# A change to a kernel

A Trainium2 kernel in raw Bass. Each change is traced through the code before it is run; then its result is given, and at the end why.

## The inputs

From the reference program:

~~~python
D_MODEL = 1024
BATCH = 1
SEQ = 512
DEPTH = 1
N_HEADS = 8
HEAD_DIM = 64
V_DIM = 2 * HEAD_DIM
QK_WIDTH = N_HEADS * 2 * HEAD_DIM
ATTN_WIDTH = N_HEADS * V_DIM
Q_BLOCK = 128
SSM_WIDTH = D_MODEL // 2
SSM_GROUP = 16
SSM_GROUPS = SSM_WIDTH // SSM_GROUP
SSM_STATE = 64
DT_MIN = 1e-3
DT_MAX = 1e-1
D_FF = 4 * D_MODEL
N_BUCKETS = 32
MAX_DISTANCE = 128
EPS = 1e-6
IN_WIDTH = 2 * QK_WIDTH + ATTN_WIDTH + SSM_WIDTH + 2 * D_MODEL
SPLITS = [QK_WIDTH, 2 * QK_WIDTH, 2 * QK_WIDTH + ATTN_WIDTH,
          2 * QK_WIDTH + ATTN_WIDTH + SSM_WIDTH,
          2 * QK_WIDTH + ATTN_WIDTH + SSM_WIDTH + D_MODEL]
kernel_name = 'hybrid_diffattn_s5_gated_block'
~~~

The reference program's inputs, by name, type and shape:

~~~text
x: float32 [1, 512, 1024]
g_mix: float32 [1, 1024]
w_in: float32 [1, 1024, 5632]
lambda_q1: float32 [1, 64]
lambda_k1: float32 [1, 64]
lambda_q2: float32 [1, 64]
lambda_k2: float32 [1, 64]
subln_g: float32 [1, 128]
rel_bias: float32 [32, 8]
ssm_a_re: float32 [1, 32, 64]
ssm_a_im: float32 [1, 32, 64]
ssm_log_dt: float32 [1, 32]
ssm_b_re: float32 [1, 32, 64, 16]
ssm_b_im: float32 [1, 32, 64, 16]
ssm_c_re: float32 [1, 32, 16, 64]
ssm_c_im: float32 [1, 32, 16, 64]
ssm_d: float32 [1, 512]
w_glu: float32 [1, 512, 2048]
w_out: float32 [1, 1024, 1024]
g_mlp: float32 [1, 1024]
w1: float32 [1, 1024, 4096]
w2: float32 [1, 4096, 1024]
g_final: float32 [1024]
~~~

## The kernel

This version passes the check below. Parts that the changes do not touch are left out, as marked.

~~~python
import math
from contextlib import ExitStack
import numpy as np
import concourse.bass as bass
from concourse import mybir
from concourse.alu_op_type import AluOpType as ALU
ACT = mybir.ActivationFunctionType
F32 = mybir.dt.float32
F32R = mybir.dt.float32r
P = 128
SEQ, D_MODEL = 512, 1024
N_HEADS, HEAD_DIM, V_DIM = 8, 64, 128
SSM_WIDTH, SSM_GROUP, SSM_GROUPS, SSM_STATE = 512, 16, 32, 64
D_FF = 4096
N_BUCKETS, MAX_DISTANCE = 32, 128
EPS = 1e-6
LAM_INIT = 0.8 - 0.6 * math.exp(-0.3 * 0)
MASKED = -1e30
TOK = SEQ // P
KT = D_MODEL // P
UT = SSM_WIDTH // P
PAIRS = SSM_GROUPS // 2
CHUNK = 8
CHUNKS = SEQ // CHUNK
TAPS = 2 * CHUNK - 1
BIAS_W = 640
SKEW = 32
BLOCKS = N_HEADS * TOK
RING = 4
U_SSM, U_V, U_GA, U_QK, U_GS, U_GLU, U_OUT, U_MLP = 0, 4, 12, 20, 36, 44, 52, 60
U_BT, U_TAPS, U_DRIVE = 10, 13, 15
CHUNKS_FF, UPS, TILES = 4, 8, 4
PRODUCTS = 7
STEPS = UPS + 2 * PRODUCTS
N_UNITS = U_MLP + STEPS * CHUNKS_FF
A11, A12, A22, S1, S2, S3, S4 = range(7)
ORDER = (A11, A12, S2, S1, S3, S4, A22)
# ... lines 38 to 44 stand in the diff
    exact = N_BUCKETS // 2
    large = exact + (np.log(np.maximum(n, 1).astype(np.float32) / np.float32(exact)).astype(np.float32)
                     / np.float32(math.log(MAX_DISTANCE / exact)) * np.float32(N_BUCKETS - exact)).astype(np.int32)
    bucket = np.where(n < exact, n, np.minimum(large, N_BUCKETS - 1))
    return ((bucket[None, :] == np.arange(N_BUCKETS)[:, None]) & (rel >= 0)[None, :]).astype(np.float32)
def build(nc, x, g_mix, w_in, lambda_q1, lambda_k1, lambda_q2, lambda_k2, subln_g, rel_bias,
          ssm_a_re, ssm_a_im, ssm_log_dt, ssm_b_re, ssm_b_im, ssm_c_re, ssm_c_im, ssm_d,
          w_glu, w_out, g_mlp, w1, w2, g_final, onehot, out):
    ctx = ExitStack()
    base = (nc.sbuf_base + 63) // 64 * 64
    at = {"next": base}
    def sb(name, shape, dt=F32, offset=None):
        size = 4 * int(np.prod(shape[1:]))
        if offset is None:
            offset = at["next"]
            at["next"] += (size + 31) // 32 * 32
        at[name] = offset
        return nc.alloc_sbuf_tensor_at(name, list(shape), dt, offset=offset)
    def sem(name):
        return ctx.enter_context(nc.semaphore(name))
    ident = sb("ident", [P, P])
    hT_hi = sb("hT_hi", [P, KT, SEQ], F32R)
    hT_lo = sb("hT_lo", [P, KT, SEQ], F32R)
    raw = sb("raw", [P, RING, 1024])
    w_hi = sb("w_hi", [P, RING, 1024], F32R)
    w_lo = sb("w_lo", [P, RING, 1024], F32R)
    mixA = sb("mixA", [P, TOK, D_MODEL])
    V = sb("V", [P, TOK, D_MODEL])
    u_sb = sb("u_sb", [P, TOK, SSM_WIDTH])
# ... lines 74 to 77 left out
    S = sb("S", [P, 2, PAIRS, CHUNKS])
    qT = sb("qT", [P, 2, SEQ])
    kT = sb("kT", [P, 2, SEQ])
    bias = sb("bias", [P, 2, SEQ])
    Pm = sb("Pm", [P, 2, 2, SEQ])
# ... lines 83 to 89 left out
    cols = sb("cols", [P, 2 * KT + UT])
# ... lines 91 to 98 left out
    sums = sb("sums", [P, 2, 2])
# ... lines 100 to 106 left out
    pt = at["qT"]
    prm = sb("prm", [PAIRS, 20, P], offset=pt)
    b_nat = sb("b_nat", [P, 2, PAIRS, SSM_GROUP], offset=pt + 10240)
    c_nat = sb("c_nat", [P, 2, UT, 2, SSM_STATE], offset=pt + 12288)
# ... lines 111 to 113 left out
    cols_nat = sb("cols_nat", [2 * KT + UT, P], offset=pt + 23552)
# ... lines 115 to 118 left out
    lamv = sb("lamv", [P, 2, 2, HEAD_DIM], offset=at["BT"])
# ... lines 120 to 127 left out
    taps = sb("taps", [P, UT, TAPS * SSM_GROUP], offset=at["S"])
# ... lines 129 to 137 left out
    yg = sb("yg", [P, UT, SEQ], offset=at["CL"])
    mixS = sb("mixS", [P, TOK, D_MODEL], offset=at["V"])
    gT_hi = sb("gT_hi", [P, UT, SEQ], F32R, offset=at["qT"])
    gT_lo = sb("gT_lo", [P, UT, SEQ], F32R, offset=at["bias"])
    zt = sb("zt", [P, 2, SEQ], offset=at["Pm"] + 4096)
# ... lines 143 to 157 left out
    ps = ctx.enter_context(nc.psum_tensor("ps", [P, 8, 512], F32))
    g1_col, g2_col, d_col = cols[:, 0:KT], cols[:, KT:2 * KT], cols[:, 2 * KT:2 * KT + UT]
# ... lines 160 to 163 left out
    x_in = [sem(f"x_in{t}") for t in range(TOK)]; cols_in = sem("cols_in"); x_again = sem("x_again")
    out_stored = sem("out_stored")
    raw2_in = [sem(f"raw2_in{i}") for i in range(RING)]
    diag_set = sem("diag_set"); rstd_spread = sem("rstd_spread"); rows_rstd_set = sem("rows_rstd_set")
    f_sum = sem("f_sum"); w_sum = sem("w_sum"); plus_done = sem("plus_done"); whole_set = sem("whole_set"); p1_joined = sem("p1_joined"); p6_joined = sem("p6_joined")
    c12_joined = sem("c12_joined"); p7_joined = sem("p7_joined"); c22_joined = sem("c22_joined"); c21_joined = sem("c21_joined")
    consts_in = sem("consts_in"); prm_in = sem("prm_in"); gfin_in = sem("gfin_in")
    frow_out = sem("frow_out"); frow_done = sem("frow_done"); frow_mm = sem("frow_mm")
    bias_in = [sem(f"bias_in{i}") for i in range(2)]
    raw_in = [sem(f"raw_in{i}") for i in range(RING)]
    w_hi_done = sem("w_hi_done"); w_lo_done = sem("w_lo_done"); unit_used = sem("unit_used")
    ident_set = sem("ident_set"); tiles_set = sem("tiles_set")
    x_squared = sem("x_squared"); x_sq = sem("x_sq"); ms_sum = sem("ms_sum")
    scale_ready = sem("scale_ready"); x_rt = sem("x_rt"); x_rstd = sem("x_rstd"); x_scaled = sem("x_scaled")
    turned = sem("turned"); hT_hi_done = sem("hT_hi_done"); hT_lo_done = sem("hT_lo_done")
    u_ready = sem("u_ready"); u_copied = sem("u_copied")
    nat_ready = sem("nat_ready"); nat_copied = sem("nat_copied"); nat_added = sem("nat_added")
    gates_done = sem("gates_done"); zt_used = sem("zt_used")
    cols_turned = sem("cols_turned"); cols_copied = sem("cols_copied")
    prep = sem("prep"); lam_dots = sem("lam_dots"); args_ready = sem("args_ready")
    prm_ready = sem("prm_ready"); prm_copied = sem("prm_copied"); prep_act = sem("prep_act")
    prm_turned = sem("prm_turned")
    bb_done = sem("bb_done"); bb_spread = sem("bb_spread"); spread_set = sem("spread_set"); c_turned = sem("c_turned"); c_packed = sem("c_packed")
    u_stored = sem("u_stored"); u_loaded = sem("u_loaded"); u_paired = sem("u_paired"); ut_turned = sem("ut_turned"); ut_copied = sem("ut_copied")
    BL_done = sem("BL_done"); bt_turned = sem("bt_turned"); bt_copied = sem("bt_copied"); CL_done = sem("CL_done")
    taps_mm = sem("taps_mm"); taps_set = sem("taps_set"); taps_stored = sem("taps_stored"); toep_in = sem("toep_in")
    drive_mm = sem("drive_mm"); drive_read = sem("drive_read"); states_done = sem("states_done")
    CL_kept = sem("CL_kept"); CL_crossed = sem("CL_crossed"); S_turned = sem("S_turned")
    y_mm = sem("y_mm"); y_copied = sem("y_copied"); y_stored = sem("y_stored"); y_loaded = sem("y_loaded"); y_ordered = sem("y_ordered")
# ... lines 193 to 199 stand in the diff
    f_relu = sem("f_relu"); f_hi_done = sem("f_hi_done")
    f_sq = sem("f_sq"); f_lo_done = sem("f_lo_done"); out_ready = sem("out_ready"); gained = sem("gained")
    rows_gained = sem("rows_gained"); last_gained = sem("last_gained"); row2_ready = sem("row2_ready"); out_ready_hi = sem("out_ready_hi")
    block = ctx.enter_context(nc.Block())
    def col_unit(w, c0):
        return w[:, c0:c0 + P].rearrange("(k p) n -> p k n", p=P)
    def row_unit(w, r0, c0):
        return w[r0:r0 + 2 * P, c0:c0 + 512].rearrange("(k p) n -> p k n", p=P)
    def unit_source(u):
        if u < U_V:
            return row_unit(w_in, 256 * u, COL_U)
        if u < U_GA:
            return row_unit(w_in, 256 * ((u - U_V) % 4), COL_V + 512 * ((u - U_V) // 4))
        if u < U_QK:
            return row_unit(w_in, 256 * ((u - U_GA) % 4), COL_GA + 512 * ((u - U_GA) // 4))
        if u < U_GS:
            return col_unit(w_in, ((u - U_QK) % 2) * COL_K + P * ((u - U_QK) // 2))
        if u < U_GLU:
            return row_unit(w_in, 256 * ((u - U_GS) % 4), COL_GS + 512 * ((u - U_GS) // 4))
        if u < U_OUT:
            c = (u - U_GLU) // 2
            return row_unit(w_glu, 256 * ((u - U_GLU) % 2), (1 - c % 2) * D_MODEL + 512 * (c // 2))
        if u < U_MLP:
            return row_unit(w_out, 256 * ((u - U_OUT) % 4), 512 * ((u - U_OUT) // 4))
    NATS = 3 * 12
    def up_source(c, n):
        c0 = 1024 * c + P * n
        return w1[:, c0:c0 + P].rearrange("(k p) n -> p k n", p=P)
    def down_source(c, m):
        x, y = ((0, 0), (0, 1), (1, 1), (1, 0))[m // 2]
        r0 = 1024 * c + 512 * (m % 2)
        rows = w2[r0:r0 + 512, 512 * y:512 * y + 512].rearrange("(k x p) n -> x p k n", x=2, p=P)
        return rows[x]
# ... lines 233 to 242 left out
    def up_unit(c, n):
        return U_MLP + STEPS * c + n
    def turn_of(c, j):
        return 7 - j if c == LAST_FF and j in (3, 4) else j
    def product_unit(c, j, i):
        return U_MLP + STEPS * c + UPS + 2 * turn_of(c, j) + i
    def product_raw(j, i):
        return (raw_slot(i), raw_slot(6 + i), raw_slot(i), T1_w[:, i, :], raw_slot(2 + i), raw_slot(4 + i),
                raw_slot(6 + i))[j]
    def up_bank(c, n):
        return (6, 7, 0, 1, 6, 7, 6, 7)[n] if c == 0 else 6 + n % 2
    def product_bank(c, j, t):
        if c == LAST_FF and j >= 5:
            return 2 * (j - 5) + t
        return (0, 6, 2, 6, 4, 6, 6)[j] + t
    def product_done(eng, c, j, t):
        if t == 0:
            eng.wait_ge(nat_ready, NATS + PRODUCTS * c + turn_of(c, j) + 1)
        else:
            eng.wait_ge(unit_used, product_unit(c, j, 1) + 1)
    def last_unit(c):
        if c < 2:
            return U_V + 4 * c + 3
        if c < 4:
            return U_GA + 4 * (c - 2) + 3
        if c < 6:
            return U_GS + 4 * (c - 4) + 3
        if c < 10:
            return U_GLU + 2 * (c - 6) + 1
# ... lines 272 to 281 stand in the diff
        return (5, 6, 7, 4)[k]
    def turn_bank(g, k):
        if g == 2 and k >= 4:
            return k - 4
        return (B_T + k) % 8 if g == 0 else B_T + k % 4
    def wait_rows(eng, c, t):
        if t < TOK - 1:
            eng.wait_ge(nat_ready, (TOK - 1) * c + t + 1)
        else:
            eng.wait_ge(unit_used, last_unit(c) + 1)
    @block.sync
    def _(sp):
        for t in range(TOK):
            sp.dma_start(mixA[:, t, :], x[0, P * t:P * t + P, :]).then_inc(x_in[t], 16)
        def load_raw(u):
            if u >= RING:
                sp.wait_ge(w_lo_done, u - RING + 1)
            dst = raw[:, u % RING, :]
            src = unit_source(u)
            sp.dma_start(dst.rearrange("p (k n) -> p k n", k=src.shape[1]), src).then_inc(raw_in[u % RING], 16)
        def load_bias(h):
            if h >= 2:
                sp.wait_ge(score_read, 2 * TOK * (h - 1))
            else:
                sp.wait_ge(taps_mm, 1)
                sp.wait_ge(frow_done, 16)
            for p0 in range(0, P, SKEW):
                src = bass.AP(frow_dram.tensor, h * SKEW * BIAS_W + P - 1 - p0, [[BIAS_W - 1, SKEW], [1, SEQ]])
                sp.dma_start(bias[p0:p0 + SKEW, h % 2, :], src).then_inc(bias_in[h % 2], 16)
# ... lines 311 to 316 left out
        for src, dst in ((bass.AP(subln_g.tensor, 0, [[0, P], [1, V_DIM]]), gsub[:, :]),
                         (bass.AP(lambda_q1.tensor, 0, [[0, P], [1, HEAD_DIM]]), lamv[:, 0, 0, :]),
                         (bass.AP(lambda_k1.tensor, 0, [[0, P], [1, HEAD_DIM]]), lamv[:, 0, 1, :]),
                         (bass.AP(lambda_q2.tensor, 0, [[0, P], [1, HEAD_DIM]]), lamv[:, 1, 0, :]),
                         (bass.AP(lambda_k2.tensor, 0, [[0, P], [1, HEAD_DIM]]), lamv[:, 1, 1, :]),
# ... lines 322 to 335 left out
        def store_taps():
            sp.wait_ge(taps_set, 2 * UT)
# ... lines 338 to 355 left out
        def move_y():
            sp.wait_ge(y_copied, UT)
# ... lines 358 to 364 left out
        for u in range(RING, U_MLP):
# ... lines 366 to 385 left out
            if u == U_OUT:
                sp.wait_ge(y_mm, UT)
# ... lines 388 to 393 left out
        for c in range(CHUNKS_FF):
            for n in range(UPS):
                if c == 0 and n < RING:
                    sp.wait_ge(w_lo_done, U_MLP + n - RING + 1)
                elif c == 0:
                    sp.wait_ge(y_turned, UT)
# ... lines 400 to 417 left out
    def half_cols(t, which):
        h = last_half(t) if which else 1 - last_half(t)
        return slice(512 * h, 512 * h + 512)
# ... lines 421 to 462 left out
    def _(act):
# ... lines 464 to 478 left out
        nc.scalar.activation(cols[:, :], ps[:, turn_bank(0, KT - 1), 0:2 * KT + UT],
# ... lines 480 to 511 left out
        for t in range(TOK):
# ... lines 513 to 516 left out
            nc.scalar.activation(u_sb[:, t, :].rearrange("p (g i h) -> p i g h", g=2, i=PAIRS),
                                 ps[:, B_S + t, :].rearrange("p (i g h) -> p i g h", g=2, i=PAIRS),
# ... lines 519 to 521 left out
        def copy_c():
            for ri in range(2):
                act.wait_ge(c_turned, ri + 1)
                for g2 in range(2):
                    rows = slice(64 * g2, 64 * g2 + 64)
                    src = ps[rows, 4 + ri, :].rearrange("p (t j g h) -> p (t j) g h", t=UT, g=2, h=SSM_GROUP)
                    nc.scalar.activation(c_pk[rows, ri, :, :], src[:, :, g2, :], ACT.Identity).then_inc(c_packed, 1)
        def copy_ut():
            for n in range(UT):
# ... lines 531 to 533 left out
        def keep_cl():
            act.wait_ge(CL_done, 2)
            for g2 in range(2):
                rows = slice(64 * g2, 64 * g2 + 64)
                nc.scalar.activation(CLx[rows, g2, :, :], CL[rows, g2, :, 1:CHUNK + 1, :].rearrange("p i t h -> p i (t h)"),
                                     ACT.Identity).then_inc(CL_kept, 1)
        def copy_bt(ri):
            for n in range(UT):
                act.wait_ge(bt_turned, UT * ri + n + 1)
                nc.scalar.activation(BT[:, 4 * n:4 * n + 4, ri, :],
                                     ps[:, B_S + n, :].rearrange("p (i s) -> p i s", i=4),
                                     ACT.Identity).then_inc(bt_copied, 1)
        for u in range(U_V, U_QK):
# ... lines 547 to 560 left out
            if last:
                for t in range(TOK):
# ... lines 563 to 566 left out
                    else:
                        if c == 2:
                            act.wait_ge(bt_turned, 2 * UT)
                        nc.scalar.activation(mixA[:, t, 512 * (c - 2):512 * (c - 1)], ps[:, t, :], ACT.Tanh,
                                             scale=0.5).then_inc(nat_copied, 1)
        def copy_qk(v):
            act.wait_ge(unit_used, U_QK + v + 1)
            h = v // 2
            if h >= 2:
                act.wait_ge(score_ready, TOK * (h - 1))
# ... lines 577 to 579 left out
            dst = (qT, kT)[v % 2][:, h % 2, :]
            nc.scalar.activation(dst, ps[:, qk_bank(v), :], ACT.Identity,
                                 scale=(HEAD_DIM ** -0.5 if v % 2 == 0 else 1.0)).then_inc(qk_copied, 1)
        def exps(n):
            L = P * (n % TOK + 1)
            act.wait_ge(nmax_ready, n + 1)
            for m in range(2):
                nc.scalar.activation(Pm[:, n % 2, m, 0:L], Pm[:, n % 2, m, 0:L], ACT.Exp,
                                     bias=nmx[:, n % 2, m:m + 1],
                                     accum_out=sums[:, n % 2, m:m + 1]).then_inc(exp_done, 1)
        def copy_wT(n):
            L = P * (n % TOK + 1)
            act.wait_ge(wT_ready, n + 1)
            if n >= 2:
                act.wait_ge(pv_done, n - 1)
            nc.scalar.activation(wT[:, n % 2, 0:L], ps[:, B_WT, 0:L], ACT.Identity).then_inc(wT_copied, 1)
        def copy_y(b):
            act.wait_ge(y_mm, b + 1)
            nc.scalar.activation(y_sb[:, :, 4 * b:4 * b + 4, :].rearrange("p t i h -> p i t h"),
                                 ps[:, B_Y, :].rearrange("p (i t h) -> p i t h", i=4, t=CHUNK),
                                 ACT.Identity).then_inc(y_copied, 1)
        def square_o(h):
            act.wait_ge(pv_done, TOK * (h + 1))
            for i in range(TOK):
                n = TOK * h + i
                if n >= 1:
                    act.wait_ge(o_squared, n)
                nc.scalar.activation(osq[:, :], ps[:, B_O, P * i:P * i + P], ACT.Square,
                                     scale=rinv[:, n % 8, 0:1],
                                     accum_out=ssq[:, i, h:h + 1]).then_inc(o_squared, 1)
        def gate_tanh(c, t):
            wait_rows(act, c, t)
            nc.scalar.activation(mixS[:, t, 512 * (c - 4):512 * (c - 3)], ps[:, gate_bank(c, t), :], ACT.Tanh,
                                 scale=0.5).then_inc(nat_copied, 1)
        copy_qk(0)
        split_hi(U_QK + 2)
# ... lines 616 to 621 stand in the diff
                split_hi(U_QK + 3)
            if i == 0 and h >= 1:
                square_o(h - 1)
            if h < N_HEADS - 1:
                split_hi(U_QK + 2 * (h + 1) + i // 2 + 2)
                if a == BLOCKS - 6:
                    split_hi(U_GS + 2)
                copy_wT(a)
                copy_qk(2 * (h + 1) + i // 2)
                if a == BLOCKS - 6:
                    split_hi(U_GS + 3)
                copy_wT(a + 1)
            else:
                gate_tanh(4, i)
                copy_wT(a)
                if i == 2:
                    split_hi(U_GS + 4)
# ... lines 639 to 646 stand in the diff
                             scale=1.0 / V_DIM).then_inc(rsub_step, 1)
        for u in range(U_GS + 4, U_GLU):
            split_hi(u + 2)
            if u == U_GS + 4:
                for k in range(UT):
                    act.wait_ge(y_turned, k + 1)
                    nc.scalar.activation(yg[:, k, :], ps[:, turn_y_bank(k), :],
                                         ACT.Gelu_apprx_tanh).then_inc(gelu_done, 1)
                for k in range(UT):
                    act.wait_ge(gelu_done, k + 1)
                    nc.scalar.activation(gT_hi[:, k, :], yg[:, k, :], ACT.Identity).then_inc(gT_hi_done, 1)
        for t in range(TOK):
            gate_tanh(5, t)
        for u in range(U_GLU, U_OUT):
            split_hi(u + 2)
            c = 6 + (u - U_GLU) // 2
            if u == U_GLU + 6:
                for k in range(0, 4):
                    turn_hi(1, k, None)
            if (u - U_GLU) % 4 == 1:
                for t in range(TOK):
                    n = TOK * ((c - 6) // 2) + t
                    wait_rows(act, c, t)
                    if n >= 2:
                        act.wait_ge(zt_used, n - 1)
                    nc.scalar.activation(zt[:, n % 2, :], ps[:, t, :], ACT.Tanh, scale=0.5).then_inc(nat_copied, 1)
        for u in range(U_OUT, U_MLP):
            split_hi(u + 2)
# ... lines 675 to 794 left out
    def _(dve):
# ... lines 796 to 954 left out
        for ri in range(2):
            for g2 in range(2):
                rows, cols = slice(64 * g2, 64 * g2 + 64), slice(16 * g2, 16 * g2 + 16)
                TS(bbd[rows, ri, :, cols], Bb[rows, ri, :, :], 1.0, None, ALU.mult).then_inc(bb_spread, 1)
        split_lo()
        dve.wait_ge(c_packed, 4)
        dve.wait_ge(ut_turned, UT)
# ... lines 962 to 1026 left out
        TS(taps[:, :, own:], ps[:, B_S, :].rearrange("p (b n) -> p b n", b=UT), 1.0, None, ALU.mult).then_inc(taps_set, UT)
        dve.wait_ge(taps_set, UT)
        for b in range(UT):
# ... lines 1030 to 1036 left out
        in_re = ps[:, B_S:B_S + 2, :].rearrange("p b n -> p (b n)")
        in_im = ps[:, B_S + 2:B_S + 4, :].rearrange("p b n -> p (b n)")
# ... lines 1039 to 1046 left out
        link(TT(t[2], t[2], t[3], ALU.subtract))
        settle()
        for k in range(2):
            link(nc.vector.tensor_tensor_scan(t[2 * k + 1], decay[:, :, :].rearrange(flat), t[2 * k], 0.0,
                                              ALU.mult, ALU.add))
        split_lo()
        settle()
        link(TT(t[0], t[1], er, ALU.mult))
        link(TT(t[2], t[3], ei, ALU.mult))
        dve.wait_ge(taps_stored, 16)
        link(nc.vector.memset(S[:, :, :, 0:1], 0.0))
        settle()
        link(TT(t[1], t[1], ei, ALU.mult))
        link(TT(t[3], t[3], er, ALU.mult))
        def chunks(ap):
            return ap.rearrange("p (i c) -> p i c", c=CHUNKS)[:, :, 0:CHUNKS - 1]
        TT(S[:, 0, :, 1:], chunks(t[0]), chunks(t[2]), ALU.subtract).then_inc(states_done, 1)
        settle()
        TT(S[:, 1, :, 1:], chunks(t[1]), chunks(t[3]), ALU.add).then_inc(states_done, 1)
        def gate_a(c):
            for t in range(TOK):
                dve.wait_ge(nat_copied, TOK * (2 + c) + t + 1)
                g = mixA[:, t, 512 * c:512 * c + 512].rearrange("p (h v) -> p h v", v=V_DIM)
                STT(out=g, in0=g, scalar=1.0, in1=gsub[:, :].unsqueeze(1).to_broadcast([P, 4, V_DIM]),
                    op0=ALU.add, op1=ALU.mult).then_inc(gates_done, 1)
        split_lo_to(U_QK + 2)
        gate_a(0)
        split_lo_to(U_QK + 3)
        gate_a(1)
# ... lines 1076 to 1088 stand in the diff
            TS(nmx[:, n % 2, :], mx[:, n % 2, :], -1.0, None, ALU.mult).then_inc(nmax_ready, 1)
        def post(n):
            L = P * (n % TOK + 1)
            dve.wait_ge(exp_done, 2 * n + 2)
            nc.vector.reciprocal(rinv[:, n % 8, :], sums[:, n % 2, :]).then_inc(att_step, 1)
            dve.wait_ge(att_step, 3 * n + 1)
            STT(out=cfac[:, n % 2, :], in0=rinv[:, n % 8, 1:2], scalar=sums[:, n % 2, 0:1], in1=nlam[:, 0:1],
                op0=ALU.mult, op1=ALU.mult).then_inc(att_step, 1)
            dve.wait_ge(att_step, 3 * n + 2)
            STT(out=Pm[:, n % 2, 0, 0:L], in0=Pm[:, n % 2, 1, 0:L], scalar=cfac[:, n % 2, :],
                in1=Pm[:, n % 2, 0, 0:L], op0=ALU.mult, op1=ALU.add).then_inc(att_step, 1)
        def gate_o(h):
            dve.wait_ge(o_squared, TOK * (h + 1))
            for i in range(TOK):
                n = TOK * h + i
                g = mixA[:, i, V_DIM * h:V_DIM * h + V_DIM]
                STT(out=g, in0=ps[:, B_O, P * i:P * i + P], scalar=rinv[:, n % 8, 0:1], in1=g,
                    op0=ALU.mult, op1=ALU.mult).then_inc(o_gated, 1)
        dve.wait_ge(gates_done, 2 * TOK)
        for a in range(0, BLOCKS, 2):
            h, i = a // TOK, a % TOK
            pre(a)
            pre(a + 1)
            post(a)
            post(a + 1)
            if h < N_HEADS - 1:
                split_lo_to(U_QK + 2 * (h + 1) + i // 2 + 3)
            if a == BLOCKS - 6:
                split_lo_to(U_GS + 4)
            if a == BLOCKS - 2:
# ... lines 1119 to 1129 left out
        for k in range(UT):
# ... lines 1131 to 1134 left out
        for half in range(2):
            cols = slice(512 * half, 512 * half + 512)
# ... lines 1137 to 1157 left out
            dve.wait_ge(o_gated, BLOCKS)
            for t in range(TOK):
                dve.wait_ge(nat_added, TOK * half + t + 1)
                for h in range(4 * half, 4 * half + 4):
                    hc = slice(V_DIM * h, V_DIM * h + V_DIM)
# ... lines 1163 to 1169 left out
        def add_chunk(c, index):
            for t in range(TOK):
                wait_rows(dve, c, t)
                cols = slice(512 * (c % 2), 512 * (c % 2) + 512)
# ... lines 1174 to 1196 left out
        def f_lo(c, n):
            q, b = n // 2, (n // 2) % 2
            if n % 2 == 0:
                op, src = slice(A11, A11 + 1), fs[:, b, 0:1, 0:256]
            else:
                op, src = slice(A12, A22 + 1), fs[:, b, 1, :].rearrange("p (a t) -> p a t", a=2)
# ... lines 1203 to 1237 left out
        def plus(c, j, t, row, side, before):
            product_done(dve, c, j, t)
            dve.wait_ge(plus_done, max(0, before))
            cols = slice(512 * side, 512 * side + 512)
# ... lines 1242 to 1386 left out
    def _(pe):
# ... lines 1388 to 1391 left out
        def col_mm(u, bank, ks):
            for k in ks:
                c = slice(P * k, P * k + P)
                mm = mm3(ps[:, bank, :], w_hi[:, u % RING, c], w_lo[:, u % RING, c],
                         hT_hi[:, k, :], hT_lo[:, k, :], k == 0, k == KT - 1)
            return mm
        def row_unit_mm(u, c, r, n_rows, hi, lo, ready, per_row, tiles=range(TOK)):
            if 0 in tiles:
                pe.wait_ge(w_lo_done, u + 1)
            for t in tiles:
                if r == 0:
                    nat_free(c, t)
                for k2 in range(2):
                    k = 2 * r + k2
                    if t == 0 and ready is not None:
                        pe.wait_ge(ready, per_row + k + 1)
                    wc = slice(512 * k2, 512 * k2 + 512)
                    tc_ = slice(P * t, P * t + P)
                    mm = mm3(ps[:, t, :], hi[:, k, tc_], lo[:, k, tc_], w_hi[:, u % RING, wc],
                             w_lo[:, u % RING, wc], r == 0 and k2 == 0, r == n_rows - 1 and k2 == 1)
                if r == n_rows - 1 and t < TOK - 1:
                    mm.then_inc(nat_ready, 1)
            if TOK - 1 in tiles:
                unit_done(mm)
        def unit_done(mm):
            mm.then_inc(unit_used, 1)
        COPIED = {0: 0, 1: 1, 2: 2, 3: 3, 4: 4, 5: 5, 6: 6, 8: 7}
        ADDED = {7: 0, 9: 1, 10: 2, 11: 3}
        def nat_free(c, t):
            if c == 0:
                pe.wait_ge(hT_lo_done, KT)
            elif c == 4:
# ... lines 1424 to 1430 stand in the diff
                if t < B_WT:
                    pe.wait_ge(score_read, 2 * BLOCKS)
                elif t == B_WT:
                    pe.wait_ge(wT_copied, BLOCKS)
                else:
                    pe.wait_ge(o_gated, BLOCKS)
            elif c - 1 in COPIED:
                pe.wait_ge(nat_copied, TOK * COPIED[c - 1] + t + 1)
            else:
                pe.wait_ge(nat_added, TOK * ADDED[c - 1] + t + 1)
        def turn(g, ks, src, ready, count):
            pe.wait_ge(ready, count)
            for k in ks:
                if k >= 4:
                    pe.wait_ge(hT_lo_done, KT * g + k - 3)
                elif g == 1:
                    pe.wait_ge(qk_copied, 2 * N_HEADS)
                    pe.wait_ge(nat_copied, 5 * TOK)
                    pe.wait_ge(gelu_done, UT)
                elif g == 2:
                    pe.wait_ge(hT_lo_done, 2 * KT)
                for t in range(TOK):
                    mm = nc.tensor.transpose(ps[:, turn_bank(g, k), P * t:P * t + P], src[:, t, P * k:P * k + P],
                                             ident[:, :])
                mm.then_inc(turned, 1)
        def turn_x(t, k):
            return nc.tensor.transpose(ps[:, turn_bank(0, k), P * t:P * t + P], mixA[:, t, P * k:P * k + P],
                                       ident[:, :])
        pe.wait_ge(ident_set, 2)
        for t in range(TOK):
# ... lines 1461 to 1465 left out
            if t == 0:
                pe.wait_ge(cols_in, 16 * N_COLS)
                nc.tensor.transpose(ps[:, turn_bank(0, KT - 1), 0:2 * KT + UT], cols_nat[:, :],
                                    ident[0:2 * KT + UT, 0:2 * KT + UT]).then_inc(cols_turned, 1)
# ... lines 1470 to 1473 left out
        for u in range(U_SSM, U_V):
            pe.wait_ge(w_lo_done, u + 1)
            for t in range(TOK):
                if u == U_SSM:
                    pe.wait_ge(hT_lo_done, t + 1)
                for k in (2 * u, 2 * u + 1):
                    if t == 0:
                        pe.wait_ge(hT_lo_done, k + 1)
                    tc_, wc = slice(P * t, P * t + P), slice(512 * (k % 2), 512 * (k % 2) + 512)
                    mm = mm3(ps[:, B_S + t, :], hT_hi[:, k, tc_], hT_lo[:, k, tc_], w_hi[:, u, wc], w_lo[:, u, wc],
# ... lines 1484 to 1486 left out
                elif u == U_V - 1:
# ... lines 1488 to 1501 left out
        def turn_c():
            for ri in range(2):
# ... lines 1504 to 1507 left out
                for ut in range(UT):
# ... lines 1509 to 1511 left out
        def turn_u():
            pe.wait_ge(u_paired, 1)
            for n in range(UT):
                if n == 0:
                    pe.wait_ge(frow_out, 2)
                elif n == 1:
# ... lines 1518 to 1524 left out
        def turn_bl(ri):
            pe.wait_ge(BL_done, ri + 1)
            for n in range(UT):
                if ri:
                    pe.wait_ge(bt_copied, n + 1)
                else:
                    pe.wait_ge(ut_copied, UT)
                for j in range(4):
                    mm = nc.tensor.transpose(ps[:, B_S + n, P * j:P * j + P],
                                             BL[:, 4 * n + j, ri, :, :].rearrange("p t h -> p (t h)"), ident[:, :])
                mm.then_inc(bt_turned, 1)
        def kernel_taps():
            pe.wait_ge(bb_spread, 4)
            pe.wait_ge(CL_done, 2)
            pe.wait_ge(bt_copied, UT + 1)
            for i in range(PAIRS):
                q, b = i % 4, i // 4
                for ri in range(2):
                    mm = nc.tensor.matmul(ps[32 * q:32 * q + 32, B_S, P * b:P * b + P], bbd[:, ri, i, :],
                                          CL[:, ri, i, 0:CHUNK, :].rearrange("p t h -> p (t h)"),
                                          start=(ri == 0), stop=(ri == 1), tile_position=(0, 32 * q))
            mm.then_inc(taps_mm, 1)
        def drive():
            pe.wait_ge(bt_copied, 2 * UT)
            pe.wait_ge(taps_set, 1)
            for ri in range(2):
                for i in range(PAIRS):
                    for g2 in range(2):
                        half = slice(64 * g2, 64 * g2 + 64)
                        mm = nc.tensor.matmul(ps[half, B_S + 2 * ri + i // 8, 64 * (i % 8):64 * (i % 8) + 64],
                                              BT[:, i, ri, half], UTc[:, i, half], start=True, stop=True,
                                              tile_position=(0, 64 * g2))
                mm.then_inc(drive_mm, 1)
        def readouts(b):
            if b == 0:
                pe.wait_ge(S_turned, 64)
# ... lines 1561 to 1568 stand in the diff
                    nc.tensor.matmul(ps[half, B_Y, P * (i % 4):P * (i % 4) + P], UTc[:, i, half],
                                     toep[:, 2 * i + g2, :], start=True, stop=False, tile_position=(0, 64 * g2))
                for g2 in range(2):
                    half = slice(64 * g2, 64 * g2 + 64)
                    mm = nc.tensor.matmul(ps[half, B_Y, P * (i % 4):P * (i % 4) + P], Sx[:, g2, i, :],
                                          CLx[:, g2, i, :], start=False, stop=True, tile_position=(0, 64 * g2))
            mm.then_inc(y_mm, 1)
        def turn_y():
# ... lines 1577 to 1583 stand in the diff
                for t in range(TOK):
                    rows = y_rows[:, t, 4 * k:4 * k + 4, :, :].rearrange("p i g h -> p (i g h)")
                    mm = nc.tensor.transpose(ps[:, turn_y_bank(k), P * t:P * t + P], rows, ident[:, :])
                mm.then_inc(y_turned, 1)
        for u in range(U_V, U_QK):
            row_unit_mm(u, (u - U_V) // 4, (u - U_V) % 4, 4, hT_hi, hT_lo, None, 0)
            if u == U_V:
                turn_prm()
                bias_row()
            if u == U_V + 1:
                turn_c()
            if u == U_V + 3:
                turn_u()
            if u == U_BT:
                turn_bl(0)
            if u == U_BT + 1:
                turn_bl(1)
            if u == U_TAPS:
                kernel_taps()
            if u == U_DRIVE:
                drive()
        def qk_part(v, ks):
            u = U_QK + v
            if ks[0] == 0:
                pe.wait_ge(w_lo_done, u + 1)
                if v == 1:
                    pe.wait_ge(nat_copied, 3 * TOK + 1)
                elif v:
                    pe.wait_ge(qk_copied, 1 if v == 2 else v)
                else:
                    pe.wait_ge(drive_read, 4)
            mm = col_mm(u, qk_bank(v), ks)
            if ks[-1] == KT - 1:
# ... lines 1617 to 1635 stand in the diff
                pe.wait_ge(wT_copied, n)
            for j in range(n % TOK + 1):
                mm = nc.tensor.transpose(ps[:, B_WT, P * j:P * j + P], Pm[:, n % 2, 0, P * j:P * j + P],
                                         ident[:, :])
            mm.then_inc(wT_ready, 1)
        def pv(n):
            h, i = n // TOK, n % TOK
            pe.wait_ge(wT_copied, n + 1)
            if i == 0 and h:
                pe.wait_ge(o_gated, TOK * h)
            for j in range(i + 1):
# ... lines 1647 to 1655 stand in the diff
                    k = 2 * r + k2
                    tc_, wc = slice(P * t, P * t + P), slice(512 * k2, 512 * k2 + 512)
                    mm = mm3(ps[:, gate_bank(4, t), :], hT_hi[:, k, tc_], hT_lo[:, k, tc_], w_hi[:, u % RING, wc],
# ... lines 1659 to 1683 stand in the diff
        for j in range(2):
            row_unit_mm(U_GS + 4, 5, 0, 4, hT_hi, hT_lo, None, 0, range(j, j + 1))
            pv(BLOCKS - 2 + j)
        turn_y()
        for u in range(U_GS + 4, U_GLU):
            row_unit_mm(u, 5, u - U_GS - 4, 4, hT_hi, hT_lo, None, 0, range(2, TOK) if u == U_GS + 4 else range(TOK))
        for u in range(U_GLU, U_OUT):
            n = u - U_GLU
            row_unit_mm(u, 6 + n // 2, n % 2, 2, gT_hi, gT_lo, gT_lo_done, 0)
            if n == 5:
                turn(1, range(0, 4), mixA, mixed_done, 16)
        for u in range(U_OUT, U_MLP):
            n = u - U_OUT
            if n == 1:
                row_unit_mm(u, 10, 1, 4, hT_hi, hT_lo, hT_lo_done, KT, range(0, 2))
                turn(1, range(4, 8), mixA, mixed_done, 32)
                row_unit_mm(u, 10, 1, 4, hT_hi, hT_lo, hT_lo_done, KT, range(2, TOK))
            else:
                row_unit_mm(u, 10 + n // 4, n % 4, 4, hT_hi, hT_lo, hT_lo_done, KT)
            if n == 6:
                turn(2, range(0, 4), x2, nat_added, 3 * TOK)
        def spread_rstd():
            pe.wait_ge(diag_set, 1 + TOK)
            for t in range(TOK):
                mm = nc.tensor.matmul(ps[:, 2, P * t:P * t + P], ones[:, :], diag[:, t, :], start=True, stop=True)
            mm.then_inc(rstd_spread, 1)
        def up(c, n):
            u, bank = up_unit(c, n), up_bank(c, n)
# ... lines 1712 to 1714 left out
            elif c == 0:
                pe.wait_ge(f_relu, (0, 0, 0, 0, 1, 2, 5, 6)[n])
            elif n < 2:
# ... lines 1718 to 1720 left out
            for k in range(KT):
# ... lines 1722 to 1725 left out
                w = slice(P * k, P * k + P)
                mm = mm3(ps[:, bank, :], w_hi[:, u % RING, w], w_lo[:, u % RING, w], hT_hi[:, k, :], hT_lo[:, k, :],
                         k == 0, k == KT - 1)
            unit_done(mm)
        def product(c, j):
# ... lines 1731 to 1733 left out
            for t in range(2):
                bank, rows = product_bank(c, j, t), slice(P * t, P * t + P)
                if c == 0 and j in (0, 2, 4):
                    if j == 0:
                        pe.wait_ge(f_relu, 3 + t)
                    elif j == 2:
# ... lines 1740 to 1744 left out
                elif j == 3:
                    pe.wait_ge(plus_done, PLUS * c + 1 + t)
                elif j == 5 and c < LAST_FF:
                    pe.wait_ge(plus_done, PLUS * c + 4 + 2 * t)
                elif j == 5:
                    pe.wait_ge(p1_joined, t + 1)
                    pe.wait_ge(whole_set, t + 1)
                elif j == 6 and c < LAST_FF:
                    pe.wait_ge(plus_done, PLUS * c + 7 + t)
                elif j == 6:
                    pe.wait_ge(p6_joined, t + 1)
                for i in range(2):
# ... lines 1757 to 1759 left out
                    for k2 in range(2):
                        q, w = 2 * i + k2, slice(512 * k2, 512 * k2 + 512)
# ... lines 1762 to 1765 left out
                        mm = mm3(ps[:, bank, :], fa_hi[:, op, q, rows], fa_lo[:, op, q, rows],
# ... lines 1767 to 1797 left out
~~~

## The check

Each version is built for the chip and then run in the instruction-level simulator with its race detector on. The run must end, and the outputs must be finite and agree with the reference within bounds. A version can fail by a data race, a semaphore race, a deadlock, NaN or inf, wrong values, a read of memory that it has not written, or a refusal by the build. The simulator fills memory that was never written with NaN and refuses most reads of bytes that still belong to an earlier tile. The race detector takes semaphore waits and drains, with what follows from them, as order. Queue order serves between TensorE's matmuls and transposes, except in the row-tile case below; on another engine it does not order a compute instruction's write after an earlier compute instruction's read, whatever the distance. It also counts as data races, when nothing orders them, two engines on one PSUM bank and 32-partition quadrant, reads included; two matmuls from different row tiles of one tiling mode into one bank and quadrant; and two Pool instructions in which different Q7 cores both read or both write the same 16 partitions, the cores being counted from each operand's start partition. A wait on an engine's compute instruction covers its earlier compute instructions. Most reads of SBUF or PSUM bytes last written under another tensor's name are refused, padding included.

## Change 1, to the kernel above

~~~diff
--- before.py
+++ after.py
@@ -38,7 +38,7 @@
 PLUS = 10
 LAST_FF = CHUNKS_FF - 1
 COL_Q, COL_K, COL_V, COL_U, COL_GA, COL_GS = 0, 1024, 2048, 3072, 3584, 4608
-B_SCORE, B_WT, B_O, B_QK, B_Y, B_S, B_T = 0, 2, 3, 4, 7, 4, 4
+B_SCORE, B_WT, B_O, B_QK, B_GATE, B_Y, B_S, B_T = 0, 2, 3, 4, 5, 7, 4, 4
 def bucket_onehot():
     rel = SEQ - 1 - np.arange(BIAS_W)
     n = np.maximum(rel, 0)
@@ -193,7 +193,7 @@
     y_turned = sem("y_turned"); gelu_done = sem("gelu_done")
     gT_hi_done = sem("gT_hi_done"); gT_lo_done = sem("gT_lo_done")
     qk_copied = sem("qk_copied")
-    score_ready = sem("score_ready"); score_read = sem("score_read"); nmax_ready = sem("nmax_ready")
+    score_ready = sem("score_ready"); first_map = sem("first_map"); score_read = sem("score_read"); nmax_ready = sem("nmax_ready")
     exp_done = sem("exp_done"); att_step = sem("att_step"); wT_ready = sem("wT_ready")
     wT_copied = sem("wT_copied"); pv_done = sem("pv_done"); o_squared = sem("o_squared")
     o_gated = sem("o_gated"); rsub_step = sem("rsub_step"); mixed_done = sem("mixed_done")
@@ -272,10 +272,15 @@
         return U_OUT + 4 * (c - 10) + 3
     def qk_bank(v):
         return B_SCORE if v == 1 else B_QK
-    def score_bank(n, m):
-        return (B_SCORE, 5)[n % 2] + m
+    SCORE_ORDER = ((1, 0), (2, 1), (2, 0), (1, 1), (0, 0), (0, 1), (3, 0), (3, 1))
+    def score_place(n, m):
+        i = n % TOK
+        bank, c0 = ((B_SCORE + m, 0), (5, 256 * m), (B_SCORE + m, P), (6 + m, 0))[i]
+        return ps[:, bank, c0:c0 + P * (i + 1)]
+    def scores_needed(n):
+        return TOK * (n // TOK) + (3, 1, 3, 4)[n % TOK]
     def gate_bank(c, t):
-        return (B_QK, B_Y)[t % 2] if c == 4 else t
+        return (B_QK, B_GATE)[t % 2] if c == 4 else t
     def ut_bank(n):
         return (6, 7, 4, 5)[n]
     def turn_y_bank(k):
@@ -616,6 +621,8 @@
         copy_qk(1)
         for a in range(0, BLOCKS, 2):
             h, i = a // TOK, a % TOK
+            if i == 0 and 1 <= h <= UT:
+                copy_y(h - 1)
             exps(a)
             exps(a + 1)
             if a == 0:
@@ -639,8 +646,6 @@
                     split_hi(U_GS + 5)
                 gate_tanh(4, i + 1)
                 copy_wT(a + 1)
-            if i == 0 and 1 <= h <= UT:
-                copy_y(h - 1)
         square_o(N_HEADS - 1)
         act.wait_ge(o_squared, BLOCKS)
         nc.scalar.activation(ssq[:, :, :], ssq[:, :, :], ACT.Sqrt, bias=eps_t[:, :],
@@ -1076,13 +1081,13 @@
         def pre(n):
             h, i = n // TOK, n % TOK
             L = P * (i + 1)
-            dve.wait_ge(score_ready, n + 1)
+            dve.wait_ge(score_ready, scores_needed(n))
             dve.wait_ge(bias_in[h % 2], 16 * (P // SKEW) * (h // 2 + 1))
             if n >= 2:
                 dve.wait_ge(wT_ready, n - 1)
             for m in range(2):
                 nc.vector.tensor_tensor_reduce(
-                    out=Pm[:, n % 2, m, 0:L], in0=ps[:, score_bank(n, m), 0:L],
+                    out=Pm[:, n % 2, m, 0:L], in0=score_place(n, m),
                     in1=bias[:, h % 2, SEQ - L:SEQ], scale=1.0, scalar=-3e38,
                     op0=ALU.add, op1=ALU.max, accum_out=mx[:, n % 2, m:m + 1]).then_inc(score_read, 1)
             dve.wait_ge(score_read, 2 * n + 2)
@@ -1424,7 +1429,7 @@
                 if t == 0:
                     pe.wait_ge(qk_copied, 2 * N_HEADS)
                 elif t == 1:
-                    pe.wait_ge(y_copied, UT)
+                    pe.wait_ge(score_read, 2 * (BLOCKS - 2))
                 else:
                     pe.wait_ge(nat_copied, TOK * c + t - 1)
             elif c == 5:
@@ -1561,8 +1566,7 @@
                 pe.wait_ge(CL_kept, 2)
                 pe.wait_ge(CL_crossed, 32)
                 pe.wait_ge(toep_in, 16 * CHUNK)
-            if b:
-                pe.wait_ge(y_copied, b)
+            pe.wait_ge(score_read, 2 * TOK * (b + 1))
             for i in range(4 * b, 4 * b + 4):
                 for g2 in range(2):
                     half = slice(64 * g2, 64 * g2 + 64)
@@ -1577,7 +1581,7 @@
             pe.wait_ge(y_ordered, TOK)
             pe.wait_ge(y_copied, UT)
             for k in range(UT):
-                if turn_y_bank(k) in (B_QK, B_Y):
+                if turn_y_bank(k) in (B_QK, B_GATE):
                     pe.wait_ge(nat_copied, 5 * TOK)
                 else:
                     pe.wait_ge(score_read, 2 * BLOCKS)
@@ -1617,19 +1621,25 @@
                 unit_done(mm)
         for v in range(2):
             qk_part(v, range(KT))
-        def scores(n):
-            h, i = n // TOK, n % TOK
-            L = P * (i + 1)
+        def scores(h):
             pe.wait_ge(qk_copied, 2 * h + 2)
-            if n < 2:
+            if h == 0:
                 pe.wait_ge(nat_copied, 4 * TOK)
             else:
-                pe.wait_ge(score_read, 2 * n - 2)
-            for m in range(2):
+                pe.wait_ge(score_read, 2 * TOK * h)
+            for i, m in SCORE_ORDER:
+                L = P * (i + 1)
+                if (i, m) == (1, 1):
+                    pe.wait_ge(first_map, h + 1)
+                if (i, m) == (TOK - 1, 0) and 1 <= h <= UT:
+                    pe.wait_ge(y_copied, h)
                 rows = slice(HEAD_DIM * m, HEAD_DIM * m + HEAD_DIM)
-                mm = nc.tensor.matmul(ps[:, score_bank(n, m), 0:L], qT[rows, h % 2, P * i:P * i + P],
+                mm = nc.tensor.matmul(score_place(TOK * h + i, m), qT[rows, h % 2, P * i:P * i + P],
                                       kT[rows, h % 2, 0:L], start=True, stop=True)
-            mm.then_inc(score_ready, 1)
+                if (i, m) == (1, 0):
+                    mm.then_inc(first_map, 1)
+                elif m == 1 and i != 2:
+                    mm.then_inc(score_ready, 2 if i == 0 else 1)
         def turn_w(n):
             pe.wait_ge(att_step, 3 * n + 3)
             if n:
@@ -1647,9 +1657,10 @@
                 mm = nc.tensor.matmul(ps[:, B_O, P * i:P * i + P], wT[:, n % 2, P * j:P * j + P],
                                       V[:, j, V_DIM * h:V_DIM * h + V_DIM], start=(j == 0), stop=(j == i))
             mm.then_inc(pv_done, 1)
-        def gate_tile(t):
-            nat_free(4, t)
-            for r in range(4):
+        def gate_tile(t, rs):
+            if rs[0] == 0:
+                nat_free(4, t)
+            for r in rs:
                 u = U_GS + r
                 pe.wait_ge(w_lo_done, u + 1)
                 for k2 in range(2):
@@ -1659,25 +1670,34 @@
                              w_lo[:, u % RING, wc], k == 0, k == KT - 1)
                 if t == TOK - 1:
                     unit_done(mm)
-            if t < TOK - 1:
+            if t < TOK - 1 and rs[-1] == 3:
                 mm.then_inc(nat_ready, 1)
         for a in range(0, BLOCKS, 2):
             h, i = a // TOK, a % TOK
-            if a and i == 0:
+            if a:
                 pv(a - 2)
             if a == 0:
                 qk_part(2, range(0, 2))
-            scores(a)
-            scores(a + 1)
-            if a and i:
-                pv(a - 2)
-            if a:
-                pv(a - 1)
+            if i == 0:
+                scores(h)
+                if a:
+                    pv(a - 1)
             for j in range(2):
                 if h == N_HEADS - 1:
-                    gate_tile(i + j)
+                    gate_tile(i + j, range(0, 1))
+                    if i and j == 0:
+                        pv(a - 1)
+                    gate_tile(i + j, range(1, 4))
                 else:
-                    qk_part(2 * (h + 1) + i // 2, (range(2, 6), range(6, 8))[j] if a == 0 else range(4 * j, 4 * j + 4))
+                    v = 2 * (h + 1) + i // 2
+                    if a == 0:
+                        qk_part(v, (range(2, 6), range(6, 8))[j])
+                    elif i and j == 0:
+                        qk_part(v, range(0, 2))
+                        pv(a - 1)
+                        qk_part(v, range(2, 4))
+                    else:
+                        qk_part(v, range(4 * j, 4 * j + 4))
                 turn_w(a + j)
             if i == 2 and h < UT:
                 readouts(h)
~~~

### Trace

1. Hunks in order.
 - Constants: adds B_GATE = 5; B_Y stays 7.
 - Semaphores: adds `first_map`.
 - `score_bank` becomes `SCORE_ORDER`, `score_place` and `scores_needed`; scores use banks 0, 1, 5, 6, 7. `gate_bank(4, t)` becomes 4 or 5.
 - ACT: `copy_y(h - 1)` moves from the end of a trip to its start.
 - DVE `pre`: new `score_ready` count, new in0.
 - `nat_free(4, 1)`: waits `score_read` 60 instead of `y_copied`.
 - `readouts`: waits `score_read` 8(b+1) instead of `y_copied` b.
 - `turn_y`: bank test uses B_GATE.
 - PE `scores` handles a whole head; `gate_tile` takes `rs`; the loop moves `pv(a - 2)` and `pv(a - 1)` and splits `qk_part`.

2. Places. i=0: banks 0/1, columns 0:128. i=1: bank 5, columns 0:256 and 256:512. i=2: banks 0/1, columns 128:512. i=3: banks 6/7, columns 0:512. No overlap inside a head, and each fits a 2 KiB bank. Widths equal L, so in0 matches `bias[:, h % 2, SEQ - L:SEQ]`. The PE writes PSUM and DVE takes one PSUM input, both legal.

3. Does `start=True` on a shared bank damage an older score? The Trainium skill's PSUM page says the flag clears the bits of the bank, not its data. Every score is one matmul with start and stop, so nothing accumulates later. Closed.

4. Row tiles. m=0 reads partitions 0:64 and m=1 reads 64:128, so they are different row tiles. Bank 0 gets (2,0) and (0,0), both m=0. Bank 1 gets (2,1) and (0,1), both m=1. Banks 6 and 7 get one each. Bank 5 gets (1,0) then (1,1), which is the hazard. `if (i, m) == (1, 1): pe.wait_ge(first_map, h + 1)` stands before (1,1), and (1,0) increments `first_map` on its own matmul, issued earlier. The semaphore orders the pair. Between heads, (1,1) of h-1 and (1,0) of h are separated by `score_read` 8h, which DVE reaches only after waiting on `score_ready`. Closed.

5. Counts. In SCORE_ORDER: (1,0) first_map; (2,1), (2,0) none; (1,1) +1 gives 1; (0,0) none; (0,1) +2 gives 3; (3,0) none; (3,1) +1 gives 4. Needs: i=1 is 1, i=0 and i=2 are 3, i=3 is 4. Count 1 follows both maps of i=1; count 3 follows both maps of i=0 and i=2; count 4 follows all. Head 7: 28+4 = 32. `copy_qk`'s `score_ready, TOK * (h - 1)` means scores(h-2) are all complete, so its qT/kT slot is free. An increment above 1 on a compute semaphore already stands in `taps_set, UT`, and no wait here needs value 2. Closed.

6. PE writes against DVE reads. DVE starts with `pre(4h)`, which waits for 3; PE may then write only banks 6 and 7 of that head, while pre(4h) reads 0 and 1 and pre(4h+1) reads 5. pre(4h+3) waits for 4. In heads 0 to 6 later PE work in the head uses bank 4 (`qk_part`), 2, 3, and bank 7 in `readouts`; head 7's gate tiles are taken in step 12. The next `scores` waits `score_read` 2*TOK*h, the count after pre(4h-1). Closed.

7. First use of banks 5, 6, 7. `drive` used banks 4 to 7; `qk_part(0)` waits `drive_read` 4 on the PE before scores(0). The lines that increment it are left out, but `in_re` and `in_im` cover all four banks and that wait is unchanged. Bank 0 was also `qk_bank(1)`: scores(0) waits `qk_copied` 2, and `nat_copied` 16 frees banks 0 to 3. Closed.

8. Bank 7 shared with y. Trip a=2, h=0: `readouts(0)` waits `score_read` 8, so pre(3) has read bank 7. Trip a=4: ACT runs copy_y(0) after y_mm 1; scores(1) waits `y_copied` 1 before (3,0), hence before (3,1) in bank 7. readouts(1) waits `score_read` 16, after that. Its order after copy_y(0) follows from the `y_copied` wait. Last: readouts(3) at a=14, copy_y(3) at a=16, scores(4) waits `y_copied` 4; h=5 to 7 need none. `y_copied` counts one per copy. Closed.

9. Does this make a cycle? At a=4h ACT stops in copy_y(h-1) until `y_mm` h. PE issues readouts(h-1) at the end of trip 4h-2; its new wait is met by pre(4h-1), which precedes the post that turn_w(4h-1) needed. ACT had done copy_wT(4h-1) in its previous trip. PE then passes pv(4h-2) and reaches scores(h), whose `y_copied` comes from an ACT instruction ahead of exps. Before the change ACT would also have stopped there, at exps(4h), which needs scores(4h) issued after that readout. So the unprinted sources of `S_turned` and `toep_in` face no new blocking. Closed.

10. pv placement. a=2: pv(0) waits wT_copied 1, then qk k=0,1, pv(1), k=2,3, turn_w(2), k=4..7, turn_w(3). copy_wT(2) waits pv_done 1 and copy_wT(3) waits pv_done 2; both pvs precede the needed turns. Trip 4: pv(2), scores(1), pv(3), then qk 0..3 and 4..7. square_o(0) needs pv_done 4, issued after scores(1), while exps(4) ahead of it needs only scores(1). Trip 6: pv(4) waits `o_gated` 4. The placement of gate_o(0) is in omitted lines. If in DVE's a=4 trip, it needs only square_o. If in a=6, pre(6) needs wT_ready 5 (turn_w(4)), scores already exist, and ACT's exps(6) follow copy_wT(5); none needs pv(4). Closed either way.

11. qk_part pieces: 0..1, 2..3, 4..7 cover all eight k once; the `ks[0] == 0` waits run once and unit completion runs at k=7. a=0 gives 0..1, 2..5, 6..7. pv in bank 3 between does not touch bank 4. Closed.

12. Gates, head 7. t=1 writes bank 5, last read by pre(29). `score_read` 60 counts two for each of n=0..29. pre(29) follows pre(28) on DVE before post(28), so PE can wait there after turn_w(28) without a cycle. t=2 waits `nat_copied` 17, t=3 waits 18, matching the tanh of tiles 0 and 1. The split calls do r=0, then r=1..3; the free wait occurs only at `rs[0] == 0`, `nat_ready` only at `rs[-1] == 3`, and t=3 signals four units. pv(29) between writes bank 3. ACT's copy_wT(30) needs pv(28) and copy_wT(31) needs pv(29), both already issued by then. Closed.

13. Aliases. mixS lies on V; gate_tanh(4,t) writes columns 0:512, heads 0 to 3, while pv(26) onward reads columns 768:1024. Those four heads' pv instructions precede the gate matmuls on PE. gT_hi over qT comes after y_turned, after every score on PE. Closed.

14. `turn_y` banks 5, 6, 7, 4: 5 and 4 wait `nat_copied` 20, the last gate tanh; 6 and 7 wait `score_read` 64, with `y_copied` 4 already waited for. c=5 tiles use banks 0 to 3 with the old waits, still correct for scores in 0 and 1. The early copy_y keeps its `y_mm` wait; the layout of y_sb is omitted, so nothing more is claimed there.

15. Weighing: no printed line yields a fault. The riskiest new access is the pair of row tiles in bank 5, closed by `pe.wait_ge(first_map, h + 1)`; next is bank 7 between scores and readouts, closed by `score_read` 8(b+1) and `y_copied` h. The forecast is a pass, with residual doubt only over omitted lines.

Verdict before the run: it passes the check (chance of passing: 88 in 100).

### Result

The version passed the check.

## Why change 1 passed

A near version failed with a data race:

~~~text
PsumBankConflict: PSUM bank conflict (core 0): PE WRITE(ps) and the earlier PE WRITE(ps) both use PSUM bank 5, partitions 0-31, and nothing orders them: the earlier instruction is PE instruction #731 and engine PE is only synchronized with PE instructions through #720. PSUM collision: two Tensor Engine matmuls from different row tiles (stationary operands at SBUF partitions 0 and 64, tiling mode 64x128) write the same PSUM bank quadrant (partitions 0-127 and 0-127) without ordering. The PE array runs different row tiles of one tiling mode concurrently; on trn2 this is NRT error 1004 (PSUM_COLLISION) at 4 or more fp32 columns per matmul and silently wrong sums at 1-2 columns.
[cut]
~~~

From that version to this one (the hunks that bear on the fault; one other is left out):

~~~diff
--- before.py
+++ after.py
@@ -194,5 +194,5 @@
     gT_hi_done = sem("gT_hi_done"); gT_lo_done = sem("gT_lo_done")
     qk_copied = sem("qk_copied")
-    score_ready = sem("score_ready"); score_read = sem("score_read"); nmax_ready = sem("nmax_ready")
+    score_ready = sem("score_ready"); first_map = sem("first_map"); score_read = sem("score_read"); nmax_ready = sem("nmax_ready")
     exp_done = sem("exp_done"); att_step = sem("att_step"); wT_ready = sem("wT_ready")
     wT_copied = sem("wT_copied"); pv_done = sem("pv_done"); o_squared = sem("o_squared")
@@ -273,5 +273,5 @@
     def qk_bank(v):
         return B_SCORE if v == 1 else B_QK
-    SCORE_ORDER = (0, 2, 1, 3)
+    SCORE_ORDER = ((1, 0), (2, 1), (2, 0), (1, 1), (0, 0), (0, 1), (3, 0), (3, 1))
     def score_place(n, m):
         i = n % TOK
@@ -1628,13 +1628,17 @@
             else:
                 pe.wait_ge(score_read, 2 * TOK * h)
-            for i in SCORE_ORDER:
+            for i, m in SCORE_ORDER:
                 L = P * (i + 1)
-                if i == TOK - 1 and 1 <= h <= UT:
+                if (i, m) == (1, 1):
+                    pe.wait_ge(first_map, h + 1)
+                if (i, m) == (TOK - 1, 0) and 1 <= h <= UT:
                     pe.wait_ge(y_copied, h)
-                for m in range(2):
-                    rows = slice(HEAD_DIM * m, HEAD_DIM * m + HEAD_DIM)
-                    mm = nc.tensor.matmul(score_place(TOK * h + i, m), qT[rows, h % 2, P * i:P * i + P],
-                                          kT[rows, h % 2, 0:L], start=True, stop=True)
-                mm.then_inc(score_ready, 1)
+                rows = slice(HEAD_DIM * m, HEAD_DIM * m + HEAD_DIM)
+                mm = nc.tensor.matmul(score_place(TOK * h + i, m), qT[rows, h % 2, P * i:P * i + P],
+                                      kT[rows, h % 2, 0:L], start=True, stop=True)
+                if (i, m) == (1, 0):
+                    mm.then_inc(first_map, 1)
+                elif m == 1 and i != 2:
+                    mm.then_inc(score_ready, 2 if i == 0 else 1)
         def turn_w(n):
             pe.wait_ge(att_step, 3 * n + 3)
~~~

The tightest place is bank 5. `score_place` puts both maps of the i = 1 block there, in columns 0:256 and 256:512. Map 0 takes its stationary operand from `qT` partitions 0:64 and map 1 from 64:128, so the two matmuls are different row tiles writing one bank and quadrant. The skill's PSUM page forbids such overlap and leaves the ordering to software; TensorE queue order does not give it.

The passing version lets (1, 0) do `mm.then_inc(first_map, 1)` and makes (1, 1) follow `pe.wait_ge(first_map, h + 1)`. `SCORE_ORDER` puts (2, 1) and (2, 0) between them, probably to hide the wait.

The near version walked `(0, 2, 1, 3)` with an inner `for m in range(2)`, so the maps of i = 1 went back to back with no wait. Its message fits: bank 5, operands at partitions 0 and 64, the earlier write being PE #731 while PE is synchronized with PE only through #720. That these are the two i = 1 matmuls is likely; the message does not name them. Before the change, `score_bank(n, m)` gave each map its own bank.

On a chip. No chip run of this version is shown, and a pass in the simulator leaves that open.

The trace in hindsight. The forecast was right. Step 4 decided it: it found bank 5 as the only bank with two row tiles inside a head and closed it with the `first_map` wait. The recount agrees: `score_ready` runs 1, 3, 4 per head and ends at 32, `score_read` 60 covers blocks 0 to 29, and scores(4) waits for `y_copied` 4 before its (3, 0) matmul. The pass bears out, for the simulator, the order on bank 7 in step 8 and the absence of a cycle in step 9. Step 10 argued both placements of `gate_o(0)`, whose call is in left-out lines; steps 7 and 14 also touched left-out lines (`drive_read`, the layout of `y_sb`).

To carry over. When two half-height matmuls of one tiling mode (stationary operands at partitions 0 and 64) write one PSUM bank and quadrant, look for a wait that covers the first, or an explicit drain, before the second, since disjoint columns and TensorE queue order do not separate row tiles.
